# A change to a kernel

A Trainium2 kernel in Tile. Each change is traced through the code before it is run; then its result is given, and at the end why.

## The inputs

From the reference program:

~~~python
D_MODEL = 2048
BATCH = 1
SEQ = 256
DEPTH = 1
HYENA_WIDTH = 1024
CONV_WIDTH = 3
FILTER_EMB_DIM = 33
FILTER_HIDDEN = 64
DECAY_TARGET = 1e-2
FAST_DECAY_PCT = 0.3
SLOW_DECAY_PCT = 1.5
DECAY_SHIFT = 0.05
N_HEADS = 8
QK_NOPE_DIM = 128
QK_ROPE_DIM = 64
V_HEAD_DIM = 128
Q_LORA_RANK = 512
KV_LORA_RANK = 256
ROPE_THETA = 10000.0
Q_BLOCK = 128
ATTN_WIDTH = N_HEADS * V_HEAD_DIM
MIX_WIDTH = HYENA_WIDTH + ATTN_WIDTH
IN_PROJ_WIDTH = 3 * HYENA_WIDTH + Q_LORA_RANK + KV_LORA_RANK + QK_ROPE_DIM
D_FF = 5632
NORM_EPS = 1e-6
kernel_name = "hybrid_hyena_mla_convffn_sandwich"
_drawn_inputs = setup_inputs
def setup_inputs(seed: int = 0) -> dict:
    key = jax.random.key(seed)
    ks = jax.random.split(key, 32)
    f32 = jnp.float32
    def nrm(k, shape, scale):
        return jax.random.normal(k, shape, f32) * scale
    def gain(k, n):
        return 1.0 + 0.05 * jax.random.normal(k, (DEPTH, n), f32)
    return {
        "x": nrm(ks[0], (BATCH, SEQ, D_MODEL), 1.0),
        "pre_mix_gain": gain(ks[1], D_MODEL),
        "w_in": nrm(ks[2], (DEPTH, D_MODEL, IN_PROJ_WIDTH), D_MODEL ** -0.5),
        "hyena_conv_w": nrm(ks[3], (DEPTH, CONV_WIDTH, 3 * HYENA_WIDTH), CONV_WIDTH ** -0.5),
        "hyena_conv_b": nrm(ks[4], (DEPTH, 3 * HYENA_WIDTH), 0.02),
        "filt_w1": nrm(ks[5], (DEPTH, FILTER_EMB_DIM, FILTER_HIDDEN), FILTER_EMB_DIM ** -0.5),
        "filt_b1": nrm(ks[6], (DEPTH, FILTER_HIDDEN), 0.02),
        "filt_freq1": 1.0 + 0.1 * jax.random.normal(ks[7], (DEPTH, FILTER_HIDDEN), f32),
        "filt_w2": nrm(ks[8], (DEPTH, FILTER_HIDDEN, FILTER_HIDDEN), FILTER_HIDDEN ** -0.5),
        "filt_b2": nrm(ks[9], (DEPTH, FILTER_HIDDEN), 0.02),
        "filt_freq2": 1.0 + 0.1 * jax.random.normal(ks[10], (DEPTH, FILTER_HIDDEN), f32),
        "filt_w3": nrm(ks[11], (DEPTH, FILTER_HIDDEN, 2 * HYENA_WIDTH), FILTER_HIDDEN ** -0.5),
        "hyena_bias": nrm(ks[12], (DEPTH, HYENA_WIDTH), 0.5),
        "q_norm_gain": gain(ks[13], Q_LORA_RANK),
        "w_uq": nrm(ks[14], (DEPTH, Q_LORA_RANK, N_HEADS * (QK_NOPE_DIM + QK_ROPE_DIM)), Q_LORA_RANK ** -0.5),
        "kv_norm_gain": gain(ks[15], KV_LORA_RANK),
        "w_ukv": nrm(ks[16], (DEPTH, KV_LORA_RANK, N_HEADS * (QK_NOPE_DIM + V_HEAD_DIM)), KV_LORA_RANK ** -0.5),
        "hyena_out_gain": gain(ks[17], HYENA_WIDTH),
        "attn_out_gain": gain(ks[18], ATTN_WIDTH),
        "w_out": nrm(ks[19], (DEPTH, MIX_WIDTH, D_MODEL), MIX_WIDTH ** -0.5),
        "post_mix_gain": gain(ks[20], D_MODEL),
        "pre_ffn_gain": gain(ks[21], D_MODEL),
        "w_up": nrm(ks[22], (DEPTH, D_MODEL, 2 * D_FF), D_MODEL ** -0.5),
        "ffn_conv_w": nrm(ks[23], (DEPTH, CONV_WIDTH, D_FF), CONV_WIDTH ** -0.5),
        "ffn_conv_b": nrm(ks[24], (DEPTH, D_FF), 0.02),
        "w_down": nrm(ks[25], (DEPTH, D_FF, D_MODEL), D_FF ** -0.5),
        "post_ffn_gain": gain(ks[26], D_MODEL),
    }
def setup_inputs(seed=0):
    import zlib
    import numpy as np
    out = dict(_drawn_inputs(seed))
    spreads = {}
    factors = {'hyena_conv_b': 2.808, 'filt_b1': 3.223, 'ffn_conv_b': 5.011}
    for name, (base, spread) in spreads.items():
        noise = np.random.default_rng([zlib.crc32(name.encode()), seed]).standard_normal(out[name].shape)
        drawn = base * np.exp(spread * noise) if base else spread * noise
        out[name] = __import__('jax').numpy.asarray(drawn.astype(out[name].dtype))
    for name, factor in factors.items():
        out[name] = (out[name] * factor).astype(out[name].dtype)
    return out
~~~

## The kernel

This version passes the check below. Parts that the changes do not touch are left out, as marked.

~~~python
import math
from contextlib import ExitStack
import numpy as np
import concourse.bacc as bacc
import concourse.bass as bass
import concourse.tile as tile
from concourse import mybir
from concourse.bass_utils import run_bass_kernel_spmd
from concourse.masks import make_identity
F32 = mybir.dt.float32
F32R = mybir.dt.float32r
AF = mybir.ActivationFunctionType
ALU = mybir.AluOpType
AX = mybir.AxisListType
P = 128
D = 2048
S = 256
KD = D // P
HW = 1024
NH = 8
RQ = 512
RKV = 256
ROPE = 64
DFF = 5632
NF = DFF // P
EPS = 1e-6
EMB = 33
FH = 64
SCALE = (128 + ROPE) ** -0.5
MAGIC = 12582912.0
C1 = 6.28125
# ... lines 32 to 39 stand in the diff
V_HCB = 104
V_HBIAS = 128
V_QG = 136
V_KVG = 140
V_HG = 142
V_AG = 150
# ... lines 46 to 48 left out
def _body(ctx, tc, a):
# ... lines 50 to 52 left out
    const = ctx.enter_context(tc.tile_pool(name="const", bufs=1))
    wp = ctx.enter_context(tc.tile_pool(name="wp", bufs=4))
    psA = ctx.enter_context(tc.tile_pool(name="psA", bufs=4, space=bass.MemoryType.PSUM))
    psB = ctx.enter_context(tc.tile_pool(name="psB", bufs=4, space=bass.MemoryType.PSUM))
    def acc(name):
        return psA.tile([P, 512], F32, tag="acc", name=name)
    def mi(name):
        return psB.tile([P, 512], F32, tag="mi", name=name)
    vec = const.tile([P, V_ALL], F32, name="vec")
    ident = const.tile([P, P], F32, name="ident")
    ones = const.tile([P, P], F32, name="ones")
    neghalf = const.tile([P, 1], F32, name="neghalf")
    def vc(i):
        return vec[:, i : i + 1]
    def split(dst, src):
        nc.scalar.copy(dst[0], src)
        nc.vector.tensor_sub(dst[1], src, dst[0].bitcast(F32))
    def split_scaled(hi, lo, src, g):
        nc.scalar.activation(hi, src, AF.Copy, scale=g)
        nc.vector.scalar_tensor_tensor(lo, src, g, hi.bitcast(F32), op0=ALU.mult, op1=ALU.subtract)
    def mm3(ps, lh, ll, rh, rl, first, last):
        nc.tensor.matmul(ps, lhsT=lh, rhs=rh, start=first, stop=False)
        nc.tensor.matmul(ps, lhsT=lh, rhs=rl, start=False, stop=False)
        nc.tensor.matmul(ps, lhsT=ll, rhs=rh, start=False, stop=last)
    def wmm(ps, wh, wl, xt, first, last):
        nc.tensor.matmul(ps, lhsT=wh, rhs=xt, start=first, stop=False)
        nc.tensor.matmul(ps[:, :, 0, :], lhsT=wl, rhs=xt[:, :, 0, :], start=False, stop=last)
    def as4(ps):
        return ps.rearrange("p (b j t) -> p b j t", b=2, j=2)
# ... lines 82 to 85 left out
    def stage(src, n, name, pool=None):
        raw = wp.tile([P, 1024], F32, tag="raw", name=name)
        nc.sync.dma_start(raw[:, :n], src)
        pool = pool or wp
        h = pool.tile([P, 1024], F32R, tag="wh", name=name + "h")
        l = pool.tile([P, 1024], F32R, tag="wl", name=name + "l")
        split((h[:, :n], l[:, :n]), raw[:, :n])
        return h, l
    def rms_scale(ss, n, name, pool, bufs=4):
        v = pool.tile([P, 1], F32, tag="rv", name=name + "v", bufs=bufs)
        nc.vector.tensor_scalar(v, ss, 1.0 / n, EPS, op0=ALU.mult, op1=ALU.add)
        r = pool.tile([P, 1], F32, tag="rr", name=name + "r", bufs=bufs)
        nc.gpsimd.tensor_tensor(r, v, neghalf, op=ALU.pow)
        return r
    def bcast_rows(ps, r, b, pool, nm):
# ... lines 101 to 106 stand in the diff
    xTp = l_stack.enter_context(tc.tile_pool(name="xTp", bufs=1, side="left"))
    xT = [xTp.tile([P, 2, 2, P], F32R, name=f"xT{k}") for k in range(KD)]
    ya = [yp.tile([P, S], F32, name=f"ya{i}") for i in range(8)]
    yh = [yp.tile([P, S], F32, name=f"yh{i}") for i in range(8)]
    sqa = yp.tile([P, S], F32, name="sqa")
    sqh = yp.tile([P, S], F32, name="sqh")
    rbx = yp.tile([P, S], F32, name="rbx")
    rope = yp.tile([P, 2, 2, ROPE], F32, name="rope")
    tabk = [spec.tile([P, 2, 2, P], F32R, name=f"tabk{i}") for i in range(2)]
    tabf = [spec.tile([P, 2, 2, P], F32R, name=f"tabf{i}") for i in range(2)]
    tabi = [spec.tile([P, 2, 2, S], F32R, name=f"tabi{i}") for i in range(2)]
    h2 = spec.tile([FH, S], F32, name="h2")
    pre_stack = es()
    pre = pre_stack.enter_context(tc.tile_pool(name="pre", bufs=1, side="right"))
    x = a["x"]
    zT = pre.tile([EMB, S], F32, name="zT")
    fv = pre.tile([FH, 4], F32, name="fv")
# ... lines 124 to 166 stand in the diff
                                op0=ALU.add, op1=ALU.mult)
        kk = pre.tile([FH, S], F32, tag="skk", name=name + "k")
        nc.vector.tensor_scalar(kk, arg, 1.0 / (2 * math.pi), MAGIC, op0=ALU.mult, op1=ALU.add)
        nc.vector.tensor_scalar(kk, kk, -MAGIC, None, op0=ALU.add)
        for c in (C1, C2, C3):
# ... lines 172 to 196 stand in the diff
        sin2 = rope[:, b, 1, 32:64].unsqueeze(1).to_broadcast((P, n, 32))
        t = pool.tile([P, n, ROPE], F32, tag="rot", name="rot", bufs=2)
        nc.vector.tensor_tensor(dst, src, cosv, op=ALU.mult)
        nc.vector.tensor_tensor(t[:, :, 0:32], src[:, :, 32:64], sin1, op=ALU.mult)
# ... lines 201 to 240 stand in the diff
        pqs = [mi(f"q{g}{b}") for b in range(2)]
        for k in range(4):
            wh, wl = wq[k // 2]
            c = (k % 2) * 384
# ... lines 245 to 264 stand in the diff
        for h in range(2):
            for k in range(2):
                o = k * 512 + h * P
                mm3(kps[:, h * S : (h + 1) * S], wkv[0][:, o : o + P], wkv[1][:, o : o + P],
                    cT[4 + k][:, :, 0, :], cT[4 + k][:, :, 1, :], k == 0, k == 1)
        split(kT, kps)
        vps = mi(f"v{g}")
        for b in range(2):
            for k in range(2):
                o = k * 512 + 256
# ... lines 275 to 284 stand in the diff
                o = sc[:, b * S : (b + 1) * S]
                c = h * S + b * P
                mm3(o, qT[0][:, c : c + P], qT[1][:, c : c + P],
                    kT[0][:, h * S : (h + 1) * S], kT[1][:, h * S : (h + 1) * S], True, False)
                mm3(o, qr[0][:, b * P : (b + 1) * P], qr[1][:, b * P : (b + 1) * P],
                    kpr[h][0], kpr[h][1], False, True)
            mx = at.tile([P, 2], F32, tag="mx", name=f"mx{g}{h}", bufs=2)
            nc.vector.reduce_max(mx, sc.rearrange("p (b k) -> p b k", b=2), axis=AX.X)
            nc.vector.tensor_scalar(mx, mx, -SCALE, None, op0=ALU.mult)
            p = at.tile([P, 2, S], F32, tag="p", name=f"p{g}{h}", bufs=2)
            sm = at.tile([P, 2], F32, tag="sm", name=f"sm{g}{h}", bufs=2)
            for b in range(2):
                nc.scalar.activation(p[:, b, :], sc[:, b * S : (b + 1) * S], AF.Exp,
                                     bias=mx[:, b : b + 1], scale=SCALE, accum_out=sm[:, b : b + 1])
# ... lines 299 to 316 stand in the diff
                mm3(yps[:, 0:S], v[0][:, o : o + P], v[1][:, o : o + P],
                    ph[0][:, kb * S : (kb + 1) * S], ph[1][:, kb * S : (kb + 1) * S], kb == 0, kb == 1)
            i = 2 * g + h
            nc.scalar.copy(ya[i], yps[:, 0:S])
            square_sum(sqa, ya[i], i, "a")
    def square_sum(dst, y, i, nm):
        if i == 0:
            nc.gpsimd.tensor_tensor(dst, y, y, op=ALU.mult)
        else:
            t = yp.tile([P, S], F32, tag="sqt", name=f"sq{nm}{i}")
            nc.gpsimd.tensor_tensor(t, y, y, op=ALU.mult)
            nc.gpsimd.tensor_tensor(dst, dst, t, op=ALU.add)
    def conv3(dst, src, wv, bv):
        nc.scalar.activation(dst, src, AF.Identity, bias=vc(bv), scale=vc(wv + 1))
        nc.vector.scalar_tensor_tensor(dst[:, 1:], src[:, : S - 1], vc(wv), dst[:, 1:],
# ... lines 332 to 344 stand in the diff
            hw = hy.tile([P, 2, S], F32, tag=f"p{1 + par}", name=f"hw{i}{par}")
            nc.vector.tensor_mul(hw.rearrange("p d c -> p (d c)"), ph, win)
# ... lines 347 to 354 stand in the diff
                    hl[0][:, cs, :], hl[1][:, cs, :], True, True)
            eo.append(ps)
        o = hy.tile([P, 512], F32, tag="p1", name=f"Ko{i}")
        nc.scalar.mul(o, eo[1], 1.0 / S)
        K = [hy.tile([P, 2, S], F32, tag=f"K{ft}", name=f"K{i}{ft}") for ft in range(2)]
# ... lines 360 to 375 stand in the diff
            join(z, pss[c], hy, "jl", f"jl{i}{gi}{c}")
            nc.gpsimd.tensor_tensor(z, z, rbx, op=ALU.mult)
# ... lines 378 to 395 stand in the diff
            for cs in range(2):
                mm3(ps[:, cs * S : (cs + 1) * S], tabf[0][:, par, cs, :], tabf[1][:, par, cs, :],
                    uT[0][:, par, :], uT[1][:, par, :], True, True)
# ... lines 399 to 404 stand in the diff
        Y = []
        for ft in range(2):
            p1 = hy.tile([P, 2, S], F32, tag="p1", name=f"p1{i}{ft}")
            p2 = hy.tile([P, 2, S], F32, tag="p2", name=f"p2{i}{ft}")
            nc.vector.tensor_tensor(p1, PM[ft], K[ft][:, 0:1, :].to_broadcast((P, 2, S)), op=ALU.mult)
            nc.vector.tensor_tensor(p2, PM[ft], K[ft][:, 1:2, :].to_broadcast((P, 2, S)), op=ALU.mult)
            yv = PM[ft]
            if ft == 0:
                nc.gpsimd.tensor_tensor(yv[:, 0, :], p1[:, 0, :], p2[:, 1, :], op=ALU.subtract)
                nc.vector.tensor_tensor(yv[:, 1, :], p1[:, 1, :], p2[:, 0, :], op=ALU.add)
            else:
                nc.gpsimd.tensor_tensor(yv[:, 0, :], p1[:, 1, :], p2[:, 0, :], op=ALU.add)
                nc.vector.tensor_tensor(yv[:, 1, :], p1[:, 0, :], p2[:, 1, :], op=ALU.subtract)
# ... lines 418 to 423 stand in the diff
                for cs in range(2):
# ... lines 425 to 468 stand in the diff
    rb2 = hp.tile([P, S], F32, name="rb2")
    hn_stack = es()
    hnp = hn_stack.enter_context(tc.tile_pool(name="hnp", bufs=1, side="left"))
# ... lines 472 to 530 stand in the diff
            o = slice(c * 512, (c + 1) * 512)
            nc.vector.scalar_tensor_tensor(h[b][:, o], tmp[b][:, o], r1, h[b][:, o],
                                           op0=ALU.mult, op1=ALU.add)
            pt = acc(f"hT{b}{c}")
            for i in range(4):
                nc.tensor.transpose(pt[:, i * P : (i + 1) * P],
# ... lines 537 to 549 stand in the diff
    fpa = fpa_stack.enter_context(tc.tile_pool(name="fpa", bufs=1, side="right"))
    NFA = 12
    fT = [fpa.tile([P, 2, S], F32R, name=f"fT{k}") for k in range(NFA)]
    def up_tail(n, pg, pu):
        g = fq.tile([P, S], F32, tag="g", name=f"g{n}")
        u = fq.tile([P, S], F32, tag="u", name=f"u{n}")
        join(g, pg, fq, "jl", f"jg{n}")
        nc.gpsimd.tensor_tensor(g, g, rb2, op=ALU.mult)
        join(u, pu, fq, "jl", f"ju{n}")
        nc.gpsimd.tensor_tensor(u, u, rb2, op=ALU.mult)
        t = fq.tile([P, S], F32, tag="t", name=f"t{n}")
        conv3(t, g, V_FCW + 3 * n, V_FCB + n)
# ... lines 562 to 582 stand in the diff
            fT += [fpb.tile([P, 2, S], F32R, name=f"fT{k}") for k in range(NFA, NF)]
        pg, pu = as4(acc(f"pg{n}")), as4(mi(f"pu{n}"))
        chs = [stage(a["w_up"][n, kq], 1024, f"wup{n}{kq}") for kq in range(4)]
        for which, ps in ((0, pg), (1, pu)):
            for k in range(KD):
                wh, wl = chs[k // 4]
# ... lines 589 to 591 left out
    hn_stack.close()
    fin = ctx.enter_context(tc.tile_pool(name="fin", bufs=1, side="left"))
    gbf = fin.tile([P, D], F32, name="gbf")
    nc.gpsimd.dma_start(gbf, a["post_ffn_gain"].partition_broadcast(P))
    tmpf = [fin.tile([P, D], F32, name=f"tmpf{b}") for b in range(2)]
# ... lines 597 to 608 stand in the diff
    L = S
    t = np.linspace(0.0, 1.0, L, dtype=f32)[:, None]
    bands = (EMB - 1) // 2
    w = (f32(2.0 * math.pi) * np.arange(L, dtype=f32) / f32(L)).astype(f32)
# ... lines 613 to 618 left out
    win = (np.exp(-t * deltas[None, :]) + f32(0.05)).astype(f32)
    winb = win.copy()
    winb[0] = 0.0
    eo = np.concatenate([np.arange(0, L, 2), np.arange(1, L, 2)])
# ... lines 623 to 628 left out
    rope = np.stack([np.cos(ra), rs], 1).reshape(2, P, 2, ROPE).transpose(1, 0, 2, 3)
    i = np.arange(S, dtype=np.float64)
    half = math.pi * np.outer(2 * i + 1, 2 * i + 1) / 1024.0
# ... lines 632 to 648 left out
    wh = w_in[:, : 3 * HW].reshape(4, 4, P, 3, 4, 256)[:, :, :, [1, 2, 0]]
# ... lines 650 to 691 left out
~~~

## The check

Each version is built for the chip and then run in the instruction-level simulator with its race detector on. The run must end, and the outputs must be finite and agree with the reference within bounds. A version can fail by a data race, a semaphore race, a deadlock, NaN or inf, wrong values, a read of memory that it has not written, or a refusal by the build. The simulator fills memory that was never written with NaN and refuses most reads of bytes that still belong to an earlier tile. Tile gives a tile its slot at its first write; tiles of one tag take their slots in the order in which the code first writes them, while other ready work may be reordered; a deadlock over slots is found when the kernel is built.

## Change 1, to the kernel above

~~~diff
--- before.py
+++ after.py
@@ -32,8 +32,6 @@
 C2 = float(np.float32(np.round((2 * math.pi - C1) * 2.0**21) / 2.0**21))
 C3 = float(np.float32(2 * math.pi - C1 - C2))
 PI_LO = 3.1415925
-SEQ = ("I00 A0 K0 I01 B0 I02 C0 A1 H0 I10 B1 K1 I11 C1 A2 I12 B2 H1 I20 C2 A3 K2 I21 B3 I22 C3 H2 "
-       "I30 NA K3 I31 I32 H3").split()
 V_PREMIX = 0
 V_PREFFN = 16
 V_HCW = 32
@@ -101,6 +99,12 @@
         dg = pool.tile([P, P], F32, tag="dg", name=f"dg{nm}{b}", bufs=2)
         nc.vector.tensor_scalar(dg, ident, r, None, op0=ALU.mult)
         nc.tensor.matmul(ps[:, b * P : (b + 1) * P], lhsT=ones, rhs=dg, start=True, stop=True)
+    chains = []
+    def turn():
+        for c in list(chains):
+            if next(c, False) is False:
+                chains.remove(c)
+    make_identity(nc, ident)
     l_stack = es()
     yp = l_stack.enter_context(tc.tile_pool(name="yp", bufs=1, side="left"))
     spec = l_stack.enter_context(tc.tile_pool(name="spec", bufs=1, side="left"))
@@ -124,43 +128,43 @@
     fw1 = pre.tile([EMB, FH], F32, name="fw1")
     fw2 = pre.tile([FH, FH], F32, name="fw2")
     nc.scalar.dma_start(vec, a["vec"])
-    for t, nm in ((zT, "zT"), (fw1, "filt_w1"), (fv, "fvec"), (fw2, "filt_w2")):
-        nc.gpsimd.dma_start(t, a[nm])
-    make_identity(nc, ident)
     nc.vector.memset(ones, 1.0)
     nc.vector.memset(neghalf, -0.5)
     ssp = [pre.tile([P, 4], F32, name=f"ssp{b}") for b in range(2)]
-    pq = [acc("pq0"), mi("pq1")]
-    pk = [acc("pk0"), mi("pk1")]
-    for c in range(4):
-        xr = []
-        for b in range(2):
-            t = pre.tile([P, 512], F32, tag="xr", name=f"x{b}{c}", bufs=6)
+    xr = {}
+    def load_x(c):
+        for b in range(2):
+            t = pre.tile([P, 512], F32, tag="xr", name=f"x{b}{c}", bufs=8)
             nc.sync.dma_start(t, x[b * P : (b + 1) * P, c * 512 : (c + 1) * 512])
-            xr.append(t)
+            xr[b, c] = t
+    def turn_x(c):
         for k in range(4 * c, 4 * c + 4):
             pt = (acc if k % 2 else mi)(f"xt{k}")
             for b in range(2):
-                nc.tensor.transpose(pt[:, b * P : (b + 1) * P], xr[b][:, (k % 4) * P : (k % 4 + 1) * P], ident)
+                nc.tensor.transpose(pt[:, b * P : (b + 1) * P], xr[b, c][:, (k % 4) * P : (k % 4 + 1) * P], ident)
             src = pt[:, :S].rearrange("p (b t) -> p b t", b=2)
             split_scaled(xT[k][:, :, 0, :], xT[k][:, :, 1, :], src, vc(V_PREMIX + k))
-            wh, wl = stage(a["w_mla"][k], 832, f"wm{k}")
+    pq = [acc("pq0"), mi("pq1")]
+    pk = [acc("pk0"), mi("pk1")]
+    rx = []
+    def row_scales():
+        for c in range(4):
+            while (1, c) not in xr:
+                yield
             for b in range(2):
-                for ps, c0, c1 in ((pq[b], 0, 512), (pk[b], 512, 832)):
-                    mm3(ps[:, : c1 - c0], xT[k][:, b, 0, :], xT[k][:, b, 1, :],
-                        wh[:, c0:c1], wl[:, c0:c1], k == 0, k == KD - 1)
-        for b in range(2):
-            junk = pre.tile([P, 512], F32, tag="junk", name=f"jx{b}{c}", bufs=2)
-            nc.scalar.activation(junk, xr[b], AF.Square, accum_out=ssp[b][:, c : c + 1])
-    rx = []
-    for b in range(2):
-        ss = pre.tile([P, 1], F32, tag="ss", name=f"ss{b}", bufs=2)
-        nc.vector.reduce_sum(ss, ssp[b], axis=AX.X)
-        rx.append(rms_scale(ss, D, f"rx{b}", yp))
-    prb = mi("prb")
-    for b in range(2):
-        bcast_rows(prb, rx[b], b, pre, "x")
-    nc.scalar.copy(rbx, prb[:, :S])
+                junk = pre.tile([P, 512], F32, tag="junk", name=f"jx{b}{c}", bufs=2)
+                nc.scalar.activation(junk, xr[b, c], AF.Square, accum_out=ssp[b][:, c : c + 1])
+            yield
+        for b in range(2):
+            ss = pre.tile([P, 1], F32, tag="ss", name=f"ss{b}", bufs=2)
+            nc.vector.reduce_sum(ss, ssp[b], axis=AX.X)
+            rx.append(rms_scale(ss, D, f"rx{b}", yp))
+        yield
+        yield
+        prb = mi("prb")
+        for b in range(2):
+            bcast_rows(prb, rx[b], b, pre, "x")
+        nc.scalar.copy(rbx, prb[:, :S])
     def sin_layer(ps, i, name, h):
         arg = pre.tile([FH, S], F32, tag="sarg", name=name + "a")
         nc.vector.tensor_scalar(arg, ps, fv[:, 2 * i : 2 * i + 1], fv[:, 2 * i + 1 : 2 * i + 2],
@@ -172,25 +176,57 @@
             nc.vector.scalar_tensor_tensor(arg, kk, -c, arg, op0=ALU.mult, op1=ALU.add)
         nc.vector.tensor_scalar(arg, arg, PI_LO, -PI_LO, op0=ALU.min, op1=ALU.max)
         nc.scalar.activation(h, arg, AF.Sin)
-    p1 = mi("f1")
-    nc.tensor.matmul(p1[:FH, :S], lhsT=fw1, rhs=zT, start=True, stop=True)
-    h1 = pre.tile([FH, S], F32, name="h1")
-    sin_layer(p1[:FH, :S], 0, "s1", h1)
-    p2 = mi("f2")
-    nc.tensor.matmul(p2[:FH, :S], lhsT=fw2, rhs=h1, start=True, stop=True)
-    sin_layer(p2[:FH, :S], 1, "s2", h2)
-    nc.gpsimd.dma_start(rope, a["rope"])
-    for nm, dst, n in (("tab_k", tabk, 512), ("tab_f", tabf, 512), ("tab_i", tabi, 1024)):
-        raw = pre.tile([P, 1024], F32, tag="tabraw", name=nm, bufs=2)
-        nc.gpsimd.dma_start(raw[:, :n], a[nm])
-        split([t.rearrange("p a b c -> p (a b c)") for t in dst], raw[:, :n])
+    def filter_net():
+        for t, nm in ((zT, "zT"), (fw1, "filt_w1"), (fv, "fvec"), (fw2, "filt_w2"), (rope, "rope")):
+            nc.gpsimd.dma_start(t, a[nm])
+        yield
+        yield
+        p1 = mi("f1")
+        nc.tensor.matmul(p1[:FH, :S], lhsT=fw1, rhs=zT, start=True, stop=True)
+        h1 = pre.tile([FH, S], F32, name="h1")
+        sin_layer(p1[:FH, :S], 0, "s1", h1)
+        yield
+        raws = []
+        for nm, n in (("tab_k", 512), ("tab_f", 512), ("tab_i", 1024)):
+            raw = pre.tile([P, n], F32, name=nm)
+            nc.gpsimd.dma_start(raw, a[nm])
+            raws.append(raw)
+        yield
+        p2 = mi("f2")
+        nc.tensor.matmul(p2[:FH, :S], lhsT=fw2, rhs=h1, start=True, stop=True)
+        sin_layer(p2[:FH, :S], 1, "s2", h2)
+        yield
+        for raw, dst in zip(raws, (tabk, tabf, tabi)):
+            split([t.rearrange("p a b c -> p (a b c)") for t in dst], raw)
+            yield
+    load_x(0)
+    wm = {k: None for k in range(KD)}
+    def load_wm(k):
+        wm[k] = stage(a["w_mla"][k], 832, f"wm{k}")
+    load_wm(0)
+    load_x(1)
+    turn_x(0)
+    chains += [row_scales(), filter_net()]
+    for k in range(KD):
+        if k % 4 == 0 and k < 12:
+            turn_x(k // 4 + 1)
+        if k % 4 == 0 and k < 8:
+            load_x(k // 4 + 2)
+        if k + 1 < KD:
+            load_wm(k + 1)
+        wh, wl = wm[k]
+        for b in range(2):
+            for ps, c0, c1 in ((pq[b], 0, 512), (pk[b], 512, 832)):
+                mm3(ps[:, : c1 - c0], xT[k][:, b, 0, :], xT[k][:, b, 1, :],
+                    wh[:, c0:c1], wl[:, c0:c1], k == 0, k == KD - 1)
+        turn()
+    assert not chains
     pre_stack.close()
     hy = l_stack.enter_context(tc.tile_pool(name="hy", bufs=1, side="left"))
     at_stack = es()
     at = at_stack.enter_context(tc.tile_pool(name="at", bufs=1, side="right"))
     cT = [at.tile([P, 2, 2, P], F32R, name=f"cT{k}") for k in range(6)]
     kpr = [[at.tile([P, S], F32R, name=f"kpr{h}{j}") for j in range(2)] for h in range(2)]
-    st = {}
     def rotate(dst, src, b, n, pool):
         cosv = rope[:, b, 0, :].unsqueeze(1).to_broadcast((P, n, ROPE))
         sin1 = rope[:, b, 1, 0:32].unsqueeze(1).to_broadcast((P, n, 32))
@@ -201,40 +237,53 @@
         nc.vector.tensor_tensor(t[:, :, 32:64], src[:, :, 0:32], sin2, op=ALU.mult)
         nc.vector.tensor_add(dst, dst, t)
     def latents():
-        kpT = mi("kpT")
-        cps = [mi(f"cps{i}") for i in range(3)]
+        lat = []
         for b in range(2):
             tq = at.tile([P, 512], F32, tag="p", name=f"latq{b}", bufs=2)
             tk = at.tile([P, 320], F32, tag="qs", name=f"latk{b}", bufs=2)
             nc.scalar.activation(tq, pq[b], AF.Copy, scale=rx[b])
             nc.scalar.activation(tk, pk[b][:, 0:320], AF.Copy, scale=rx[b])
-            st[b] = tq, tk
-        for b in range(2):
-            tq, tk = st[b]
+            lat.append((tq, tk))
+        rr = []
+        krs = []
+        for b in range(2):
+            tq, tk = lat[b]
             ss = [at.tile([P, 1], F32, tag="lss", name=f"lss{b}{i}", bufs=4) for i in range(2)]
             j = at.tile([P, 512], F32, tag="qT0", name=f"lj{b}")
             nc.scalar.activation(j, tq, AF.Square, accum_out=ss[0])
             j = at.tile([P, 512], F32, tag="kT0", name=f"lj2{b}")
             nc.scalar.activation(j[:, 0:256], tk[:, 0:256], AF.Square, accum_out=ss[1])
-            rq = rms_scale(ss[0], RQ, f"rq{b}", at)
-            rk = rms_scale(ss[1], RKV, f"rk{b}", at)
-            kr = at.tile([P, 2, 2 * ROPE], F32, tag="kr", name=f"kr{b}")
-            nc.vector.memset(kr, 0.0)
+            rr.append((rms_scale(ss[0], RQ, f"rq{b}", at), rms_scale(ss[1], RKV, f"rk{b}", at)))
+        yield
+        for b in range(2):
+            tq, tk = lat[b]
+            nc.vector.tensor_scalar(tq, tq, rr[b][0], None, op0=ALU.mult)
+            nc.vector.tensor_scalar(tk[:, 0:256], tk[:, 0:256], rr[b][1], None, op0=ALU.mult)
+            kr = at.tile([P, 2, 2 * ROPE], F32, tag="kr", name=f"kr{b}", bufs=2)
+            nc.gpsimd.memset(kr, 0.0)
             rotate(kr[:, 0:1, 0:ROPE], tk[:, 256:320].unsqueeze(1), b, 1, at)
             nc.vector.tensor_copy(kr[:, 1, ROPE:], kr[:, 0, 0:ROPE])
-            nc.vector.tensor_scalar(tq, tq, rq, None, op0=ALU.mult)
-            nc.vector.tensor_scalar(tk[:, 0:256], tk[:, 0:256], rk, None, op0=ALU.mult)
-            for h in range(2):
-                nc.tensor.transpose(kpT[:, h * S + b * P : h * S + (b + 1) * P], kr[:, h, :], ident)
+            krs.append(kr)
+        yield
+        yield
+        cps = [mi(f"cps{i}") for i in range(3)]
+        for b in range(2):
+            tq, tk = lat[b]
             for k in range(6):
                 nc.tensor.transpose(cps[k // 2][:, (k % 2) * S + b * P : (k % 2) * S + (b + 1) * P],
                                     (tq if k < 4 else tk)[:, k % 4 * P : (k % 4 + 1) * P], ident)
         for k in range(6):
             src = cps[k // 2][:, (k % 2) * S : (k % 2 + 1) * S].rearrange("p (b t) -> p b t", b=2)
             split_scaled(cT[k][:, :, 0, :], cT[k][:, :, 1, :], src, vc(V_QG + k))
+        yield
+        kpT = mi("kpT")
+        for b in range(2):
+            for h in range(2):
+                nc.tensor.transpose(kpT[:, h * S + b * P : h * S + (b + 1) * P], krs[b][:, h, :], ident)
         for h in range(2):
             split(kpr[h], kpT[:, h * S : (h + 1) * S])
-    def attn_a(g):
+        yield
+    def attention(g):
         wq = [stage(a["w_uq"][g, j], 768, f"wuq{g}{j}") for j in range(2)]
         qT = [at.tile([P, 512], F32R, tag=f"qT{j}", name=f"qT{g}{j}") for j in range(2)]
         qr = [at.tile([P, S], F32R, tag=f"qr{j}", name=f"qr{g}{j}") for j in range(2)]
@@ -245,20 +294,15 @@
             for b in range(2):
                 mm3(pqs[b][:, 0:384], cT[k][:, b, 0, :], cT[k][:, b, 1, :],
                     wh[:, c : c + 384], wl[:, c : c + 384], k == 0, k == 3)
-        wkv = stage(a["w_ukv"][g], 1024, f"wkv{g}")
-        nT = mi(f"qnT{g}")
-        rT = mi(f"qrT{g}")
+        qss = []
         for b in range(2):
             pv = pqs[b][:, 0:384].rearrange("p (h c) -> p h c", h=2)
             qs = at.tile([P, 384], F32, tag="qs", name=f"qs{g}{b}", bufs=2)
             nc.scalar.copy(qs[:, 0:256].rearrange("p (h c) -> p h c", h=2), pv[:, :, 0:P])
             rotate(qs[:, 256:384].rearrange("p (h c) -> p h c", h=2), pv[:, :, P:], b, 2, at)
-            for h in range(2):
-                nc.tensor.transpose(nT[:, h * S + b * P : h * S + (b + 1) * P],
-                                    qs[:, h * P : (h + 1) * P], ident)
-            nc.tensor.transpose(rT[:, b * P : (b + 1) * P], qs[:, 256:384], ident)
-        split(qT, nT)
-        split(qr, rT[:, 0:S])
+            qss.append(qs)
+        yield
+        wkv = stage(a["w_ukv"][g], 1024, f"wkv{g}")
         kT = [at.tile([P, 512], F32R, tag=f"kT{j}", name=f"kT{g}{j}") for j in range(2)]
         v = [at.tile([P, 512], F32R, tag=f"v{j}", name=f"v{g}{j}") for j in range(2)]
         kps = mi(f"k{g}")
@@ -275,10 +319,19 @@
                 mm3(vps[:, b * S : (b + 1) * S], cT[4 + k][:, b, 0, :], cT[4 + k][:, b, 1, :],
                     wkv[0][:, o : o + 256], wkv[1][:, o : o + 256], k == 0, k == 1)
         split(v, vps)
-        st["a"] = (qT, qr, kT, v)
-    def attn_b(g):
-        qT, qr, kT, v = st["a"]
-        st["p"] = []
+        yield
+        nT = mi(f"qnT{g}")
+        rT = mi(f"qrT{g}")
+        for b in range(2):
+            for h in range(2):
+                nc.tensor.transpose(nT[:, h * S + b * P : h * S + (b + 1) * P],
+                                    qss[b][:, h * P : (h + 1) * P], ident)
+            nc.tensor.transpose(rT[:, b * P : (b + 1) * P], qss[b][:, 256:384], ident)
+        split(qT, nT)
+        split(qr, rT[:, 0:S])
+        yield
+        yield
+        ps = []
         for h in range(2):
             sc = mi(f"sc{g}{h}")
             for b in range(2):
@@ -299,18 +352,18 @@
             nc.vector.reciprocal(sm, sm)
             for b in range(2):
                 nc.vector.tensor_scalar(p[:, b, :], p[:, b, :], sm[:, b : b + 1], None, op0=ALU.mult)
-            st["p"].append(p)
-    def attn_c(g):
-        v = st["a"][3]
+            ps.append(p)
+            yield
+        yield
         for h in range(2):
-            p = st["p"][h]
             pT = mi(f"pT{g}{h}")
             for kb in range(2):
                 for b in range(2):
                     nc.tensor.transpose(pT[:, kb * S + b * P : kb * S + (b + 1) * P],
-                                        p[:, b, kb * P : (kb + 1) * P], ident)
+                                        ps[h][:, b, kb * P : (kb + 1) * P], ident)
             ph = [at.tile([P, 512], F32R, tag=f"ph{j}", name=f"ph{g}{h}{j}") for j in range(2)]
             split(ph, pT)
+            yield
             yps = mi(f"y{g}{h}")
             for kb in range(2):
                 o = kb * S + h * P
@@ -332,13 +385,18 @@
                                        op0=ALU.mult, op1=ALU.add)
         nc.vector.scalar_tensor_tensor(dst[:, : S - 1], src[:, 1:], vc(wv + 2), dst[:, : S - 1],
                                        op0=ALU.mult, op1=ALU.add)
+    cv = {}
+    spect = {}
     def filt(i):
         w3 = hy.tile([FH, 2, 256], F32, tag="w3", name=f"w3{i}")
         nc.gpsimd.dma_start(w3, a["w3"][i])
-        eo = []
+        wins = []
         for par in range(2):
             win = hy.tile([P, 512], F32, tag="win", name=f"win{i}{par}")
             nc.gpsimd.dma_start(win, a["window"][i, par])
+            wins.append(win)
+            if par == 0:
+                yield
             ph = mi(f"h3{i}{par}")
             nc.tensor.matmul(ph, lhsT=h2[:, par * P : (par + 1) * P], rhs=w3.rearrange("p d c -> p (d c)"),
                              start=True, stop=True)
@@ -347,8 +405,15 @@
             sd = hy.tile([P, 2, S], F32, tag=f"PM{par}", name=f"sd{i}{par}")
             nc.gpsimd.tensor_tensor(sd[:, 0, :], hw[:, 0, :], hw[:, 1, :], op=ALU.add)
             nc.gpsimd.tensor_tensor(sd[:, 1, :], hw[:, 0, :], hw[:, 1, :], op=ALU.subtract)
+            wins[par] = sd
+            yield
+        eo = []
+        for par in range(2):
+            sd = wins[par]
             hl = [hy.tile([P, 2, S], F32R, tag=f"Y{par}{j}", name=f"sd{i}{par}{j}") for j in range(2)]
             split(hl, sd)
+            yield
+            yield
             ps = mi(f"K{i}{par}")
             for cs in range(2):
                 mm3(ps[:, cs * S : (cs + 1) * S], tabk[0][:, par, cs, :], tabk[1][:, par, cs, :],
@@ -360,16 +425,8 @@
         for ft, op in ((0, ALU.add), (1, ALU.subtract)):
             nc.vector.scalar_tensor_tensor(K[ft].rearrange("p c n -> p (c n)"), eo[0], 1.0 / S, o,
                                            op0=ALU.mult, op1=op)
-        st["K"] = K
-    def hyena_in(i, gi):
-        pss = [as4(acc(f"hi{i}{gi}{c}")) for c in range(2)]
-        for kq in range(4):
-            wh, wl = stage(a["w_hy"][i, gi, kq], 1024, f"why{i}{gi}{kq}")
-            for kk in range(4):
-                k = kq * 4 + kk
-                for c in range(2):
-                    o = kk * 256 + c * P
-                    wmm(pss[c], wh[:, o : o + P], wl[:, o : o + P], xT[k], k == 0, k == KD - 1)
+        spect[i] = K
+    def hyena_tail(i, gi, pss):
         tgt = (1, 2, 0)[gi]
         for c in range(2):
             z = hy.tile([P, S], F32, tag="z", name=f"z{i}{gi}{c}", bufs=2)
@@ -378,18 +435,24 @@
             t = hy.tile([P, S], F32, tag=f"cv{gi}{c}", name=f"cv{i}{gi}{c}")
             ch = tgt * 8 + 2 * i + c
             conv3(t, z, V_HCW + 3 * ch, V_HCB + ch)
-            st[("cv", gi, c)] = t
+            cv[i, gi, c] = t
             if gi == 1:
-                nc.vector.tensor_mul(t, t, st[("cv", 0, c)])
+                nc.vector.tensor_mul(t, t, cv[i, 0, c])
     def hyena_conv(i):
-        K = st["K"]
+        while (i, 1, 1) not in cv:
+            yield
+        yield
+        yield
+        us = [cv[i, 1, c] for c in range(2)]
         uT = [hy.tile([P, 2, S], F32R, tag=f"uT{j}", name=f"uT{i}{j}") for j in range(2)]
         pt = mi(f"uTp{i}")
         for par in range(2):
             for c in range(2):
                 nc.tensor.transpose(pt[:, par * S + c * P : par * S + (c + 1) * P],
-                                    st[("cv", 1, c)].rearrange("p (t e) -> p e t", e=2)[:, par, :], ident)
+                                    us[c].rearrange("p (t e) -> p e t", e=2)[:, par, :], ident)
         split([t.rearrange("p a b -> p (a b)") for t in uT], pt)
+        yield
+        yield
         eo = []
         for par in range(2):
             ps = mi(f"AB{i}{par}")
@@ -399,6 +462,7 @@
             eo.append(ps)
         o = hy.tile([P, 512], F32, tag="p1", name=f"ABo{i}")
         nc.scalar.copy(o, eo[1])
+        K = spect[i]
         PM = [hy.tile([P, 2, S], F32, tag=f"PM{ft}", name=f"PM{i}{ft}") for ft in range(2)]
         for ft, op in ((0, ALU.add), (1, ALU.subtract)):
             nc.vector.tensor_tensor(PM[ft].rearrange("p c n -> p (c n)"), eo[0], o, op=op)
@@ -418,6 +482,11 @@
             y = [hy.tile([P, 2, S], F32R, tag=f"Y{ft}{j}", name=f"Y{i}{ft}{j}") for j in range(2)]
             split(y, yv)
             Y.append(y)
+            yield
+        yield
+        yield
+        while (i, 2, 1) not in cv:
+            yield
         for c in range(2):
             ps = mi(f"yc{i}{c}")
             for ft in range(2):
@@ -425,44 +494,94 @@
                     mm3(ps[:, 0:S], Y[ft][0][:, cs, c * P : (c + 1) * P], Y[ft][1][:, cs, c * P : (c + 1) * P],
                         tabi[0][:, ft, cs, :], tabi[1][:, ft, cs, :], ft + cs == 0, ft + cs == 2)
             n = 2 * i + c
-            u = st[("cv", 1, c)]
-            nc.vector.scalar_tensor_tensor(u, u, vc(V_HBIAS + n), ps[:, 0:S], op0=ALU.mult, op1=ALU.add)
-            nc.vector.tensor_mul(yh[n], u, st[("cv", 2, c)])
+            nc.vector.scalar_tensor_tensor(us[c], us[c], vc(V_HBIAS + n), ps[:, 0:S], op0=ALU.mult, op1=ALU.add)
+            nc.vector.tensor_mul(yh[n], us[c], cv[i, 2, c])
             square_sum(sqh, yh[n], n, "h")
+        yield
     def channel_norm(sq, ys, gv, mix, nm):
-        rb = mi(f"rb{nm}")
         ps = mi(f"css{nm}")
         for b in range(2):
             nc.tensor.matmul(ps[:, b : b + 1], lhsT=sq[:, b * P : (b + 1) * P], rhs=ones[:, 0:1],
                              start=True, stop=True)
-        for b in range(2):
-            r = rms_scale(ps[:, b : b + 1], 1024, f"rn{nm}{b}", mixp)
-            bcast_rows(rb, r, b, mixp, "n" + nm)
+        r = [rms_scale(ps[:, b : b + 1], 1024, f"rn{nm}{b}", mixp) for b in range(2)]
+        yield
+        rb = mi(f"rb{nm}")
+        for b in range(2):
+            bcast_rows(rb, r[b], b, mixp, "n" + nm)
         for i in range(8):
             nc.vector.scalar_tensor_tensor(ys[i], ys[i], vc(gv + i), rb[:, 0:S], op0=ALU.mult, op1=ALU.mult)
             split((mix[i][:, 0, :], mix[i][:, 1, :]), ys[i])
-    latents()
-    seq = SEQ
     mix_stack = es()
-    for s in seq:
-        if s == "NA":
-            at_stack.close()
-            mixp = mix_stack.enter_context(tc.tile_pool(name="mixp", bufs=1, side="right"))
-            mix = [mixp.tile([P, 2, S], F32R, name=f"mix{k}") for k in range(KD)]
-            channel_norm(sqa, ya, V_AG, mix[0:8], "a")
-        elif s[0] == "K":
-            filt(int(s[1]))
-        elif s[0] == "A":
-            attn_a(int(s[1]))
-        elif s[0] == "B":
-            attn_b(int(s[1]))
-        elif s[0] == "C":
-            attn_c(int(s[1]))
-        elif s[0] == "I":
-            hyena_in(int(s[1]), int(s[2]))
-        else:
-            hyena_conv(int(s[1]))
-    channel_norm(sqh, yh, V_HG, mix[8:16], "h")
+    box = {}
+    def attention_chain():
+        nonlocal mixp, mix
+        yield from latents()
+        for g in range(4):
+            yield from attention(g)
+            yield
+        yield
+        at_stack.close()
+        mixp = mix_stack.enter_context(tc.tile_pool(name="mixp", bufs=1, side="right"))
+        mix = [mixp.tile([P, 2, S], F32R, name=f"mix{k}") for k in range(KD)]
+        yield from channel_norm(sqa, ya, V_AG, mix[0:8], "a")
+    mixp = mix = None
+    def hyena_chain():
+        for i in range(4):
+            yield from filt(i)
+            yield from hyena_conv(i)
+    att, hyc = attention_chain(), hyena_chain()
+    chains += [att, hyc]
+    next(att)
+    for i in range(4):
+        for gi in range(3):
+            pss = [as4(acc(f"hi{i}{gi}{c}")) for c in range(2)]
+            for kq in range(4):
+                wh, wl = stage(a["w_hy"][i, gi, kq], 1024, f"why{i}{gi}{kq}")
+                for kk in range(4):
+                    k = kq * 4 + kk
+                    for c in range(2):
+                        o = kk * 256 + c * P
+                        wmm(pss[c], wh[:, o : o + P], wl[:, o : o + P], xT[k], k == 0, k == KD - 1)
+                turn()
+            hyena_tail(i, gi, pss)
+    assert att not in chains
+    def row_units(wname, nk, half, lT, ps, hold, held, extra=None):
+        for k in range(nk):
+            w = stage(a[wname][half, k], 1024, f"{wname}{half}{k}", extra if k == nk - 1 else None)
+            for b in range(2):
+                if b == 1 and k >= nk - hold:
+                    held.append((k, w))
+                    continue
+                for c in range(2):
+                    row_emit(ps[b][c], lT, k, b, w, c, nk)
+            yield
+    def row_emit(ps, lT, k, b, w, c, nk):
+        mm3(ps, lT[k][:, 0, b * P : (b + 1) * P], lT[k][:, 1, b * P : (b + 1) * P],
+            w[0][:, c * 512 : (c + 1) * 512], w[1][:, c * 512 : (c + 1) * 512], k == 0, k == nk - 1)
+    def row_finish(ps, half, b, c, gain, tmp, ssq, pool):
+        o = half * 1024 + c * 512
+        j = pool.tile([P, 512], F32, tag="junk", name=f"j{half}{b}{c}", bufs=1)
+        nc.scalar.activation(j, ps[b][c], AF.Square, accum_out=ssq[b][:, half * 2 + c : half * 2 + c + 1])
+        nc.vector.tensor_mul(tmp[b][:, o : o + 512], ps[b][c], gain[:, o : o + 512])
+    def row_banks(new, nm):
+        return [[new(f"{nm}{b}{c}") for c in range(2)] for b in range(2)]
+    def row_r(ssq, n, nm, pool):
+        ss = pool.tile([P, 1], F32, tag="rss", name=nm + "ss", bufs=2)
+        nc.vector.reduce_sum(ss, ssq, axis=AX.X)
+        return rms_scale(ss, n, nm, pool)
+    psw = row_banks(acc, "wo0")
+    units = row_units("w_out", KD, 0, mix, psw, 0, None)
+    for _ in range(8):
+        next(units)
+        if hyc not in chains and "nh" not in box:
+            box["nh"] = 1
+            chains.append(channel_norm(sqh, yh, V_HG, mix[8:16], "h"))
+        turn()
+    while chains or "nh" not in box:
+        if "nh" not in box:
+            box["nh"] = 1
+            chains.append(channel_norm(sqh, yh, V_HG, mix[8:16], "h"))
+        turn()
     l_stack.close()
     hp = ctx.enter_context(tc.tile_pool(name="hp", bufs=1, side="left"))
     h = [hp.tile([P, D], F32, name=f"h{b}") for b in range(2)]
@@ -472,59 +591,19 @@
     hnT = [hnp.tile([P, 2, 2, P], F32R, name=f"hnT{k}") for k in range(KD)]
     pm_stack = es()
     pm = pm_stack.enter_context(tc.tile_pool(name="pm", bufs=1, side="left"))
-    up0 = pm_stack.enter_context(tc.tile_pool(name="up0", bufs=4, side="left"))
+    up0 = pm_stack.enter_context(tc.tile_pool(name="up0", bufs=5, side="left"))
+    gbm = pm.tile([P, D], F32, name="gbm")
+    nc.gpsimd.dma_start(gbm, a["post_mix_gain"].partition_broadcast(P))
     for b in range(2):
         nc.gpsimd.dma_start(h[b], x[b * P : (b + 1) * P, :])
-    def row_matmul(wname, lT, nk, gain, tmp, ssq, pool, hook, post, hold=4):
-        for half in range(2):
-            new = acc if half == 0 else mi
-            ps = [[new(f"{wname}{half}{b}{c}") for c in range(2)] for b in range(2)]
-            def emit(k, b, w, c):
-                mm3(ps[b][c], lT[k][:, 0, b * P : (b + 1) * P], lT[k][:, 1, b * P : (b + 1) * P],
-                    w[0][:, c * 512 : (c + 1) * 512], w[1][:, c * 512 : (c + 1) * 512],
-                    k == 0, k == nk - 1)
-            def finish(b, c):
-                o = half * 1024 + c * 512
-                j = pool.tile([P, 512], F32, tag="junk", name=f"j{wname}{half}{b}{c}", bufs=2)
-                nc.scalar.activation(j, ps[b][c], AF.Square,
-                                     accum_out=ssq[b][:, half * 2 + c : half * 2 + c + 1])
-                nc.vector.tensor_mul(tmp[b][:, o : o + 512], ps[b][c], gain[:, o : o + 512])
-            held = []
-            for k in range(nk):
-                w = stage(a[wname][half, k], 1024, f"{wname}{half}{k}")
-                for c in range(2):
-                    emit(k, 0, w, c)
-                if half == 1 and k >= nk - hold:
-                    held.append((k, w))
-                else:
-                    for c in range(2):
-                        emit(k, 1, w, c)
-            if half == 0:
-                for b in range(2):
-                    for c in range(2):
-                        finish(b, c)
-                continue
-            hook()
-            for c in range(2):
-                finish(0, c)
-            post(0)
-            for c in range(2):
-                for k, w in held:
-                    emit(k, 1, w, c)
-                finish(1, c)
-            post(1)
-    def row_r(ssq, n, nm, pool):
-        ss = pool.tile([P, 1], F32, tag="rss", name=nm + "ss", bufs=2)
-        nc.vector.reduce_sum(ss, ssq, axis=AX.X)
-        return rms_scale(ss, n, nm, pool)
-    gbm = pm.tile([P, D], F32, name="gbm")
-    nc.gpsimd.dma_start(gbm, a["post_mix_gain"].partition_broadcast(P))
     tmp = [pm.tile([P, D], F32, name=f"tmp{b}") for b in range(2)]
     ssq = [pm.tile([P, 4], F32, name=f"ssq{b}") for b in range(2)]
     ss2 = [pm.tile([P, 4], F32, name=f"ss2{b}") for b in range(2)]
-    first = []
-    def up_hook():
-        first.extend(stage(a["w_up"][0, kq], 1024, f"wup0{kq}", up0) for kq in range(4))
+    for _ in units:
+        pass
+    for b in range(2):
+        for c in range(2):
+            row_finish(psw, 0, b, c, gbm, tmp, ssq, pm)
     def post_mix(b):
         r1 = row_r(ssq[b], D, f"r1{b}", pm)
         for c in range(4):
@@ -537,13 +616,39 @@
                                     h[b][:, c * 512 + i * P : c * 512 + (i + 1) * P], ident)
             for i in range(4):
                 k = 4 * c + i
-                split_scaled(hnT[k][:, b, 0, :], hnT[k][:, b, 1, :], pt[:, i * P : (i + 1) * P],
-                             vc(V_PREFFN + k))
+                src = pt[:, i * P : (i + 1) * P]
+                if i % 2:
+                    hg = pm.tile([P, P], F32, tag="hg", name=f"hg{b}{k}", bufs=4)
+                    nc.scalar.activation(hnT[k][:, b, 0, :], src, AF.Copy, scale=vc(V_PREFFN + k))
+                    nc.scalar.activation(hg, src, AF.Copy, scale=vc(V_PREFFN + k))
+                    nc.gpsimd.tensor_tensor(hnT[k][:, b, 1, :], hg, hnT[k][:, b, 0, :].bitcast(F32),
+                                            op=ALU.subtract)
+                else:
+                    split_scaled(hnT[k][:, b, 0, :], hnT[k][:, b, 1, :], src, vc(V_PREFFN + k))
+            yield
+    def squares2(b):
         for c in range(4):
-            j = pm.tile([P, 512], F32, tag="junk", name=f"j2{b}{c}", bufs=2)
+            j = pm.tile([P, 512], F32, tag="junk", name=f"j2{b}{c}", bufs=1)
             nc.scalar.activation(j, h[b][:, c * 512 : (c + 1) * 512], AF.Square,
                                  accum_out=ss2[b][:, c : c + 1])
-    row_matmul("w_out", mix, KD, gbm, tmp, ssq, pm, up_hook, post_mix)
+    HOLD = 5
+    held = []
+    psw = row_banks(mi, "wo1")
+    for k, _ in enumerate(row_units("w_out", KD, 1, mix, psw, HOLD, held, up0)):
+        if k == KD - HOLD - 2:
+            first = [stage(a["w_up"][0, kq], 1024, f"wup0{kq}", up0) for kq in range(4)]
+    for c in range(2):
+        row_finish(psw, 1, 0, c, gbm, tmp, ssq, pm)
+    chain = post_mix(0)
+    for i, (c, (k, w)) in enumerate((c, kw) for c in range(2) for kw in held):
+        row_emit(psw[1][c], mix, k, 1, w, c, KD)
+        if i == HOLD - 1:
+            row_finish(psw, 1, 1, 0, gbm, tmp, ssq, pm)
+        if i % 2 and i > 4:
+            next(chain, None)
+    row_finish(psw, 1, 1, 1, gbm, tmp, ssq, pm)
+    for _ in chain:
+        pass
     mix_stack.close()
     fpa_stack = es()
     fq = fpa_stack.enter_context(tc.tile_pool(name="fq", bufs=2, side="right"))
@@ -562,21 +667,32 @@
         nc.scalar.activation(t, t, AF.Gelu_apprx_tanh)
         nc.vector.tensor_mul(u, u, t)
         split((fT[n][:, 0, :], fT[n][:, 1, :]), u)
-    pg, pu = as4(acc("pg0")), as4(mi("pu0"))
+    pgu = [as4(acc("pg0")), as4(mi("pu0"))]
+    def first_tile(b, k):
+        wh, wl = first[k // 4]
+        for which in range(2):
+            o = (k % 4) * 256 + which * P
+            ps = pgu[which]
+            nc.tensor.matmul(ps[:, b], lhsT=wh[:, o : o + P], rhs=hnT[k][:, b], start=k == 0, stop=False)
+            nc.tensor.matmul(ps[:, b, 0, :], lhsT=wl[:, o : o + P], rhs=hnT[k][:, b, 0, :],
+                             start=False, stop=k == KD - 1)
+    chain = post_mix(1)
+    for k in range(KD):
+        first_tile(0, k)
+        if k >= 6 and k % 3 == 0:
+            next(chain, None)
+    for _ in chain:
+        pass
+    for k in range(KD):
+        first_tile(1, k)
     prb2 = mi("prb2")
     for b in range(2):
-        for which, ps in ((0, pg), (1, pu)):
-            for k in range(KD):
-                wh, wl = first[k // 4]
-                o = (k % 4) * 256 + which * P
-                nc.tensor.matmul(ps[:, b], lhsT=wh[:, o : o + P], rhs=hnT[k][:, b], start=k == 0, stop=False)
-                nc.tensor.matmul(ps[:, b, 0, :], lhsT=wl[:, o : o + P], rhs=hnT[k][:, b, 0, :],
-                                 start=False, stop=k == KD - 1)
-        r2 = row_r(ss2[b], D, f"r2{b}", pm)
-        bcast_rows(prb2, r2, b, pm, "2")
+        squares2(b)
+    for b in range(2):
+        bcast_rows(prb2, row_r(ss2[b], D, f"r2{b}", pm), b, pm, "2")
     nc.scalar.copy(rb2, prb2[:, :S])
+    up_tail(0, *pgu)
     pm_stack.close()
-    up_tail(0, pg, pu)
     for n in range(1, NF):
         if n == 4:
             fpb = fpa_stack.enter_context(tc.tile_pool(name="fpb", bufs=1, side="right"))
@@ -597,12 +713,27 @@
     ssf = [fin.tile([P, 4], F32, name=f"ssf{b}") for b in range(2)]
     def post_ffn(b):
         r = row_r(ssf[b], D, f"rf{b}", fin)
-        for c in range(4):
+        for c in (2, 3, 0, 1):
             o = slice(c * 512, (c + 1) * 512)
-            nc.vector.scalar_tensor_tensor(tmpf[b][:, o], tmpf[b][:, o], r, h[b][:, o],
-                                           op0=ALU.mult, op1=ALU.add)
-            nc.scalar.dma_start(out[b * P : (b + 1) * P, o], tmpf[b][:, o])
-    row_matmul("w_down", fT, NF, gbf, tmpf, ssf, fin, lambda: None, post_ffn)
+            t = tmpf[b][:, o]
+            if c == 2:
+                nc.scalar.activation(t, t, AF.Copy, scale=r)
+                nc.gpsimd.tensor_tensor(t, t, h[b][:, o], op=ALU.add)
+            else:
+                nc.vector.scalar_tensor_tensor(t, t, r, h[b][:, o], op0=ALU.mult, op1=ALU.add)
+            nc.sync.dma_start(out[b * P : (b + 1) * P, o], t)
+    for half in range(2):
+        psd = row_banks(acc if half == 0 else mi, f"wd{half}")
+        held = []
+        for _ in row_units("w_down", NF, half, fT, psd, 4 * half, held):
+            pass
+        for b in range(2):
+            for c in range(2):
+                for k, w in held if b else ():
+                    row_emit(psd[1][c], fT, k, 1, w, c, NF)
+                row_finish(psd, half, b, c, gbf, tmpf, ssf, fin)
+            if half:
+                post_ffn(b)
     fpa_stack.close()
 def _tables():
     f32 = np.float32
~~~

### Trace

1. Hunks in order.
- `SEQ` goes; `chains`/`turn()` arrive; `make_identity` moves to the top.
- Prologue: `load_x` (`xr` bufs 6→8), `turn_x` (banks `xt{k}`), `row_scales` (`prb`), `filter_net` (`f1`, `f2`, three untagged table raws); `wm` is staged one ahead.
- `latents` and `attention` become generators: `kr` bufs=2, GpSimd memset, `cps`/`kpT`/`nT`/`rT` later.
- `filt`: the `win` load is followed by a yield; `hl` is split later; `spect`.
- `hyena_tail`, `hyena_conv` with waits on `cv`; `channel_norm` yields.
- Main loop: 12 groups × 4 turns; `row_units`; 8 `w_out` units run before `l_stack.close()`.
- `up0` 4→5, HOLD 5, `junk` bufs=1.
- `post_mix`: odd `i` uses two ScalarE reads of `pt` plus a GpSimd subtract.
- `first_tile` interleaves `pg0`/`pu0`.
- `post_ffn` order and engines; `w_down` loop.

2. Prologue slots. `pq0`, `pk0` hold 2 `acc` and `pq1`, `pk1` hold 2 `mi`, from k=0 until `latents`. The remaining two of each cycle through `xt`, `prb`, `f1`, `f2`, each evacuated inside its own segment. `xr` has 8 tiles in 8 slots. `wm[k]` and `wm[k+1]` need 2 of 4 `wh` slots. No cycle forms.

3. Prologue chains. `row_scales`: at k=0 `load_x(2)` has run, c=0,1,2 go on turns 1–3; c=3 needs `xr[1,3]`, loaded at k=4, so turn 4 idles, turn 5 squares, 6 scales, 8 writes `rbx`, and the chain is removed. `filter_net` has 2+1+1+1+3 = 8 yields and ends on turn 9. Sixteen turns satisfy `assert not chains`. `xT[4..7]` is written by `turn_x(1)` at k=0, `turn_x(3)` at k=8, both ahead of use. `vec` is loaded before `turn_x(0)`.

4. Does `att` end within 48 turns? `latents` has 5 yields. `attention` has 1+1+2+2+1+2 = 9, plus 1 in the chain: 40 in all. One more yield and one in `channel_norm` give 47 yields, 48 calls. `next(att)` plus 48 turns give 49 calls; `att` ends on turn 47. `mix` is set on turn 46, before `row_units(..., mix, ...)` reads the name.

5. `hyc` timing, with tails after turns 4, 8, 12 for i=0. `filt(0)` yields on turns 1–7; turn 8 makes `K01`, `Ko`, `K`, then enters `hyena_conv(0)`, where `(0,1,1)` is absent. Turn 9 passes, 11 `uT`, 13 `AB`/`PM`/ft0, 14 ft1, 17 `yc`, 18 `filt(1)`. The period is 17 less the wait: `filt(1)` ends on turn 25 with `(1,1,1)` present since turn 20; 27 `uT`, 29 ft0, 30 ft1, 33 `yc`, 34 `filt(2)`; `yc(2)` on 49, `yc(3)` on 65.

6. `cv` slots, bufs=1, tags `cv{gi}{c}`. `cv(0,1)` is released by `yc(0)` on turn 17, and tail(1,1) comes after turn 20: closed. `cv(1,1)` is released by `yc(1)` on turn 33, but tail(2,1) is written after turn 8+24 = 32. Its `conv3` first write on ScalarE needs slot `cv10`, still held by `cv(1,1,0)` until the vector ops of turn 33. Is this a cycle or only a stall? Those ops need `yc1c` (`mi` tiles, mm3 on `Y`, written by turn 30), `cv[1,2,c]` (turn 24) and `yh`. Tile may reorder ready work, so beside these needs tag-order and slots bind.

7. `mi` order around turn 33. `att`: turns 1–4 finish `latents`, g=0 takes turns 5–14, g=1 15–24, g=2 25–34, g=3 35–44. All `mi` tiles before `yc1` in write order (through `y20`/`pT21` on turn 33) depend on no hyena tail. `yc10`, `yc11` get slots, `cv(1,1)` frees, tail(2,1) proceeds. Stall only.

8. Next lag: tail(3,1) after turn 44 needs `cv1c`, held by `cv(2,1)` until `yc(2)` on turn 49. Tail(2,2) after 36 needs `cv2c`, freed on 33. Tail(3,0) after 40 needs `cv0c`, freed by tail(2,1). Tail(3,1): `z310` waits for `conv3`; `z311` takes the second `z` slot, so both joins run and both `acc` banks free. Tail(3,2) after 48 needs `z` slots, held by (3,1), and `cv2c`, held until `yc(2)`; its banks `hi32c` hold 2 `acc`.

9. What does `yc(2)` need? `filt(2)` on 34–41, `uT2` on 43 (reads `cv(2,1)`), `AB2` on 45, ft1 on 46, `yc2c` on turn 49, inside the first `w_out` unit. Earlier `mi` tiles: `cssa` (46), `rba` (47), depending only on attention. Tags `p1`, `PM`, `Y`, `jl`: `jl` of (3,2) waits on `z` or not, but `yc` does not use it. `wo0` needs 4 `acc` while `hi32c` hold 2; it waits, and `yc2` does not need `wo0`. `yc2` runs, `cv(2,·)` free, both tails finish, banks free. No cycle, given reordering. `wh` slots block later stages only.

10. `win` bufs=1: `win00` is read by `hw` on turn 2 before `win01` is written. `sd0` (`PM0`) is read on turn 4; `K00` stays in `mi` from turn 6 to 8, alongside `k0`, `v0` (6, split at once), `nT`, `rT` (7): at most 3–4 live. `pqs` is evacuated in its segment; `qs` waits for `latk`, released by `cps` on turn 3. Closed.

11. `junk` bufs=1 under one tag in `pm` and `fin`: consistent. `up0` bufs=5: `first` takes 4 `wh`, the k=15 stage the fifth; held k=11..14 fill the 4 `wp` slots, whose raws free on split. `first` is staged at k=9. All five fit.

12. `mi` after `w_out`: `wo1` holds 4 until `row_finish`; `pu0` follows. `hT` uses `acc`: `pg0` holds one, three cycle. `held` emits end with k=15 at i=4 and i=9, matching the finishes.

13. `first_tile` flags. `pg0` and `pu0` are separate banks. b=0 runs k=0..15 wholly, then b=1 starts with `start=True`. The Trainium skill, "PSUM — Partial Sum Buffer", states that this clears bits and not data; b=0 is complete, so its sums stand. `hnT[k][:,1]` is fully written before `first_tile(1, k)`.

14. Legality. The new `nc.gpsimd.tensor_tensor(hnT[k][:, b, 1, :], hg, ...)` has SBUF operands and a float32r output on GpSimd; the Trainium skill does not say whether GpSimd may write float32r, and this is the least certain operand. `hg` minus hi equals the low part. `gpsimd.memset(kr)` is SBUF float32.

15. Space. `pre` gains 4 KiB (`xr`); raws total 8 KiB as before. `at` gains 1 KiB. `up0` gains 8 KiB, `hg` 2 KiB, `junk` loses 2 KiB. Per partition at that phase: `wp` 48, `hp` 17, `hnp` 32, `pm` 8+16+2+2+1 ≈ 29.5, `up0` 40, right side `mixp` 32+1, `const` ≈ 2.5: ≈ 202 KiB. In bytes: 49152+17408+32768+(8192+16384+2048+2048+1024+≈500)+40960+(32768+1024+256)+(1024+`vec`) ≈ 205,560+`vec`, against about 212,800. After `mix_stack.close()`, `fq` (g,u,t,jl ×2 ≈ 8 KiB) and `fpa` 24 KiB replace 33 KiB. It fits; `V_ALL` is left out but would need over 1,800 columns.

16. `post_ffn` reads `tmpf` and `ssf` columns from both halves, all written before `post_ffn(b)`.

17. Weighing: no certain fault appears. The tightest spot is the `cv1c` slot lag of steps 6–9, closed by `nc.vector.tensor_mul(yh[n], us[c], cv[i, 2, c])`, which depends on no later tail. The GpSimd float32r write and space are the remaining risks. The forecast is a pass.

Verdict before the run: it passes the check (chance of passing: 62 in 100).

### Result

The version read memory that it had not written, or went out of bounds.

~~~text
RuntimeError: Attempt to read data for sbuf tensor yh6_114 (id: 40) accessed memory that's uninitialized
~~~

## Trying a fix

The message says that an instruction reads `yh6_114` where nothing has written it. That is `yh[6]`, which `hyena_conv(3)` writes. Its steps come on turn 65: `yc(0)` is on turn 17 and the period is 16. The main loop makes 48 turns and the eight `w_out` units 8 more, so after turn 56 `hyc` is still in `chains`. The added drain loop tests only `"nh" not in box`, so it appends `channel_norm` before turn 57. That turn reads `sqh` without its last two channel tiles; turn 58 scales `yh[0]` to `yh[7]`, seven turns before `yh[6]` and `yh[7]` exist. A repair must trace the norm's reads after `hyena_conv(3)`'s last writes, for which it is enough to start the norm once `hyc` has ended. The loop over eight units already tests `hyc not in chains`; the drain loop lacks it.

~~~diff
--- before.py
+++ after.py
@@ -579,5 +579,5 @@
         turn()
     while chains or "nh" not in box:
-        if "nh" not in box:
+        if hyc not in chains and "nh" not in box:
             box["nh"] = 1
             chains.append(channel_norm(sqh, yh, V_HG, mix[8:16], "h"))
~~~

`hyc` now leaves `chains` on turn 66, after all eight `yh` tiles and the whole of `sqh`. The loop condition stays true while `nh` is missing, so the norm is then appended and drained before units 8 to 15 read `mix[8:16]`. No tile or space is added; `cssh` and `rbh` merely come later in the `mi` order. The risk is a hidden fault in the later code, such as the new GpSimd subtract or the `w_down` tail. Chance of passing: 88 in 100.

The patched version passed the check.

The run confirms that starting the norm after `hyc` clears the unwritten read, and that no later fault, in the GpSimd subtract or the `w_down` tail, stops the check; the patched version was not run on a chip. The patch cures the fault and gives up no part of the change, since the norm needs all of `sqh`. The append inside the eight-unit loop still never fires and could be removed. The printed lines show no other place to mend.

## Why change 1 failed

The rule comes from the code: a generator's instructions are traced when `turn()` advances it, so a read traced before its writer gets no dependency on it. Before the change, program order protected these lines: the second norm was called after the whole sequence ending in `H3`.

The code settles that a chip would be harmed too (not run): `mix[14]` and `mix[15]` would come from unwritten bytes, and the norm from an incomplete `sqh`.

The trace in hindsight. No step visited the two places that append `channel_norm(sqh, yh, V_HG, mix[8:16], "h")`. Step 1 reduced them to "8 `w_out` units run before `l_stack.close()`" and never listed the `"nh"` flag. Step 5 held the deciding number, "`yc(3)` on 65", which a recount confirms, but it was never set against 48 + 8 = 56 turns. Asking who writes `yh[6]` and `yh[7]` before the moved read would have given the failure.

Step 17, "no certain fault appears", is false; this fault is certain on every schedule. The turn counts of steps 3 to 5 hold. Step 7 overstates when it says that all `mi` tiles before `yc1` "depend on no hyena tail": `uTp1` and `AB1` come before it and depend on `cv[1, 1, c]`, which tail(1,1) writes; what holds is that none depends on tail(2,1) or a later one. The risks named in step 17 (`cv1c` lag, GpSimd float32r write, space) all stand in the patched version, which passes, so none of them is what failed the check; the chip itself was not run.

To carry over. Where straight-line stages become generators advanced by turns, count the turn on which each consumer is started and set it against the turn of its producer's last write. Check that no place which can start the consumer, a drain loop included, can do so before the producer's last write has been traced, unless the consumer itself waits for it, as `hyena_conv` does on `cv`; a test that the producer has ended is enough.
